# A change to a kernel

A Trainium2 kernel in raw Bass. Each change is traced through the code before it is run; then its result is given, and at the end why.

## The inputs

From the reference program:

~~~python
D_MODEL = 1024
BATCH = 1
SEQ = 256
DEPTH = 1
HEAD_DIM = 64
N_Q_HEADS = 8
N_KV_HEADS = 2
Q_PER_KV = N_Q_HEADS // N_KV_HEADS
ATTN_WIDTH = N_Q_HEADS * HEAD_DIM
KV_WIDTH = N_KV_HEADS * HEAD_DIM
WINDOW = 128
ATT_BLOCK = 128
CHUNK = 128
N_SG_GROUPS = 8
SG_GROUP_DIM = 64
SG_WIDTH = N_SG_GROUPS * SG_GROUP_DIM
SPLIT_SIZES = (ATTN_WIDTH, KV_WIDTH, KV_WIDTH, SG_WIDTH, SG_WIDTH, D_MODEL, D_MODEL)
IN_WIDTH = sum(SPLIT_SIZES)
SPLIT_POINTS = tuple(int(v) for v in np.cumsum(SPLIT_SIZES)[:-1])
N_EXPERTS = 32
TOP_K = 4
D_EXPERT = D_MODEL
SWIGLU_LIMIT = 7.0
SWIGLU_ALPHA = 1.702
MOE_BLOCK = 256
NORM_EPS = 1e-6
kernel_name = 'hybrid_gmlp_swa_sink_moe_block'
_drawn_inputs = setup_inputs
def setup_inputs(seed: int = 0) -> dict:
    key = jax.random.key(seed)
    ks = jax.random.split(key, 28)
    L, D, E, I = DEPTH, D_MODEL, N_EXPERTS, D_EXPERT
    nrm = lambda k, shape, s: jax.random.normal(k, shape, jnp.float32) * s
    gain = lambda k, shape: 1.0 + 0.05 * jax.random.normal(k, shape, jnp.float32)
    return {
        'x': nrm(ks[0], (BATCH, SEQ, D), 1.0),
        'c': nrm(ks[1], (BATCH, D), 1.0),
        'w_mod': nrm(ks[2], (L, D, 6 * D), D ** -0.5),
        'b_mod': nrm(ks[3], (L, 6 * D), 0.02),
        'g_pre_mix': gain(ks[4], (L, D)),
        'g_post_mix': gain(ks[5], (L, D)),
        'w_in': nrm(ks[6], (L, D, IN_WIDTH), D ** -0.5),
        'b_in': nrm(ks[7], (L, IN_WIDTH), 0.02),
        'attn_sinks': nrm(ks[8], (L, N_Q_HEADS), 0.5),
        'sg_ln_g': gain(ks[9], (L, SG_WIDTH)),
        'sg_ln_b': nrm(ks[10], (L, SG_WIDTH), 0.02),
        'sg_w': nrm(ks[11], (L, N_SG_GROUPS, CHUNK, CHUNK), CHUNK ** -0.5),
        'sg_b': gain(ks[12], (L, N_SG_GROUPS, CHUNK)),
        'w_br_attn': nrm(ks[13], (L, ATTN_WIDTH, D), ATTN_WIDTH ** -0.5),
        'w_br_sg': nrm(ks[14], (L, SG_WIDTH, D), SG_WIDTH ** -0.5),
        'w_out': nrm(ks[15], (L, D, D), D ** -0.5),
        'b_out': nrm(ks[16], (L, D), 0.02),
        'g_pre_ffn': gain(ks[17], (L, D)),
        'g_post_ffn': gain(ks[18], (L, D)),
        'w_router': nrm(ks[19], (L, D, E), D ** -0.5),
        'b_router': nrm(ks[20], (L, E), 0.01),
        'w_mlp1': nrm(ks[21], (L, E, D, 2 * I), D ** -0.5),
        'b_mlp1': nrm(ks[22], (L, E, 2 * I), 0.02),
        'w_mlp2': nrm(ks[23], (L, E, I, D), I ** -0.5),
        'b_mlp2': nrm(ks[24], (L, E, D), 0.02),
    }
def setup_inputs(seed=0):
    import zlib
    import numpy as np
    out = dict(_drawn_inputs(seed))
    spreads = {}
    factors = {'b_mlp1': 5.979, 'b_mlp2': 8.0}
    for name, (base, spread) in spreads.items():
        noise = np.random.default_rng([zlib.crc32(name.encode()), seed]).standard_normal(out[name].shape)
        drawn = base * np.exp(spread * noise) if base else spread * noise
        out[name] = __import__('jax').numpy.asarray(drawn.astype(out[name].dtype))
    for name, factor in factors.items():
        out[name] = (out[name] * factor).astype(out[name].dtype)
    return out
~~~

## The kernel

This version passes the check below. Parts that the changes do not touch are left out, as marked.

~~~python
from contextlib import ExitStack
import numpy as np
import concourse.bass as bass
import concourse.mybir as mybir
F32 = mybir.dt.float32
I32 = mybir.dt.int32
ACT = mybir.ActivationFunctionType
ALU = mybir.AluOpType
AX = mybir.AxisListType
P = 128
SEQ, D = 256, 1024
TT = SEQ // P
KT = D // P
# ... lines 14 to 18 left out
HALF = 512
NQ, QW = 4, D // 4
QUARTER = 32
ALPHA, LIMIT, EPS = 1.702, 7.0, 1e-6
SLOTS, PIECE = 6, KT * D
# ... lines 24 to 27 left out
MOD_EARLY, IN_PIECES, MOD_LATE = [0, 1], [2, 4, 6, 8], [3, 5, 7, 9]
# ... lines 29 to 35 left out
def layer_program(nc, t, out):
    ctx = ExitStack()
    with ctx:
        def sb(name, shape, dt=F32):
            return ctx.enter_context(nc.sbuf_tensor(name, shape, dt))
        def sem(name):
            return ctx.enter_context(nc.semaphore(name))
        W = sb("weight_slots", [P, SLOTS, KT, D])
        h2 = sb("h2", [P, TT, D])
        ident = sb("ident", [P, P])
# ... lines 46 to 55 left out
        xg_rows, xgT, gbuf, sig, lbuf, actT, y_sb = (work_sb[:, i, :] for i in range(7))
# ... lines 57 to 78 left out
        yattT, ysgT = fb(4, SEQ), fb(4, SEQ)
# ... lines 80 to 83 left out
        x_sb = fb(TT, D)
        hT = fb(KT, SEQ)
        xn = fb(TT, D)
        at = place[0] - 2 * TT * D
        pT = front[:, at:at + 24 * P].rearrange("p (i q) -> p i q", i=24)
        at = place[0]
# ... lines 90 to 92 left out
        uT = fb(4, SEQ)
        v_sg = fb(TT, SGW)
        wT = fb(GROUPS, P)
        rows = front[:, at:at + 4 * D].rearrange("p (r n) -> p r n", r=4)
        L1 = fb(HEADS, 2 * P)
        at = place[0] - KT * SEQ
# ... lines 99 to 103 left out
        bias_out = fb(D)
        sg_bias = fb(4, P)
# ... lines 106 to 108 left out
        branch = fb(SEQ)
        f_small = fb(320)
        fs = [0]
        def fcols(n):
            fs[0] += n
# ... lines 114 to 121 stand in the diff
        mx = fcols(2 * HEADS).rearrange("p (b h) -> p b h", b=2)
        negm = fcols(2 * HEADS).rearrange("p (b h) -> p b h", b=2)
        den = fcols(2 * HEADS).rearrange("p (b h) -> p b h", b=2)
        sinkp = fcols(2 * HEADS).rearrange("p (b h) -> p b h", b=2)
        stats = fcols(TT * 6).rearrange("p (t c) -> p t c", t=TT)
        mv = fcols(TT * 2).rearrange("p (t c) -> p t c", t=TT)
        ln_rstd = fcols(TT)
# ... lines 129 to 144 left out
        sumsq_f, rstd_f = scols(TT), scols(TT)
        banks = ctx.enter_context(nc.psum_tensor("banks", [P, 8, 512], F32))
        big = banks[:, 4:8, :]
        bigf = big.rearrange("p b n -> p (b n)")
        mod_ps = banks[:, 3, :]
# ... lines 150 to 159 stand in the diff
        x_in, vecs_in, bmod_in, sgw_in, cols_in = map(sem, (
            "x_in", "vecs_in", "bmod_in", "sgw_in", "cols_in"))
        warm_ready = sem("warm_ready")
        consts_ready, masked_w = sem("consts_ready"), sem("masked_w")
        dve_step, act_step, pool_step = sem("dve_step"), sem("act_step"), sem("pool_step")
        sq_ready, xn_ready, xnT_full = sem("sq_ready"), sem("xn_ready"), sem("xnT_full")
        cact_ready, csig_ready = sem("cact_ready"), sem("csig_ready")
        k_swapped = sem("k_swapped")
        root_in, root_out = sem("root_in"), sem("root_out")
        mod_full, mod_ready = sem("mod_full"), sem("mod_ready")
        mod_evac, modT_full, late_in, lgT_full, lgT_ready = map(sem, (
            "mod_evac", "modT_full", "late_in", "lgT_full", "lgT_ready"))
        hT_dve, hT_act = sem("hT_dve"), sem("hT_act")
        z_full, z_evac = sem("z_full"), sem("z_evac")
        scores_full, logits_ready, probs_exp, probs_ready = map(sem, (
            "scores_full", "logits_ready", "probs_exp", "probs_ready"))
        negm_ready, sink_exp = sem("negm_ready"), sem("sink_exp")
        pT_full, pT_evac = sem("pT_full"), sem("pT_evac")
        att_full, att_evac = sem("att_full"), sem("att_evac")
        vsg_biased, vsg_gelu, vsg_ready, v_ready = map(sem, (
            "vsg_biased", "vsg_gelu", "vsg_ready", "v_ready"))
        mix_full, ysg_ready = sem("mix_full"), sem("ysg_ready")
        mod_rows_ready, rowb_full, rowb_evac = map(sem, (
            "mod_rows_ready", "rowb_full", "rowb_evac"))
# ... lines 184 to 190 stand in the diff
        pos_full, gates_ready, gT_full, gT_ready = map(sem, (
            "pos_full", "gates_ready", "gT_full", "gT_ready"))
        order_ready, sums_open = sem("order_ready"), sem("sums_open")
        table_ready, front_done, parked = sem("table_ready"), sem("front_done"), sem("parked")
        sel_ready, gsel_ready, bsel_ready, pool_waits, g_ready, l_ready, gl_ready, act_ready = map(
            sem, ("sel_ready", "gsel_ready", "bsel_ready", "pool_waits", "g_ready", "l_ready",
                  "gl_ready", "act_ready"))
        xg_evac, xgT_ready, gm_ready, sig_ready, actT_ready, res_ready = map(sem, (
            "xg_evac", "xgT_ready", "gm_ready", "sig_ready", "actT_ready", "res_ready"))
# ... lines 200 to 207 stand in the diff
        w_br_attn, w_br_sg = piece(t["w_br_attn"][0]), piece(t["w_br_sg"][0])
        w_out = piece(t["w_out"][0])
        w1 = t["w_mlp1"].rearrange("l e (k p) n -> (l e) p k n", p=P)
        w2 = t["w_mlp2"].rearrange("l e (k p) n -> (l e) p k n", p=P)
        x_dram = t["x"].rearrange("b (t p) n -> p (b t) n", p=P)
        out_dram = out.rearrange("b (t p) n -> p (b t) n", p=P)
        IN_W = t["w_in"].shape[2]
        x1_back = W[:, 0, 0:TT, :]
# ... lines 216 to 222 stand in the diff
        block = ctx.enter_context(nc.Block())
        @block.sync
        def _(sp):
            for n in range(FRONT_PIECES):
# ... lines 227 to 231 left out
                if n in MOD_EARLY:
                    sp.dma_start(W[:, s], w_mod[:, :, n * D:(n + 1) * D]).then_inc(slot_full[s], 16)
                elif n == IN_PIECES[0]:
                    for h in range(2):
                        sp.dma_start(W[:, s, :, h * HALF:(h + 1) * HALF],
                                     w_in[:, :, h * HALF:(h + 1) * HALF]
                                     ).then_inc((slot_full[s], in_rest_full)[h], 16)
                    sp.sem_inc(rest_may_go, 1)
                elif n in IN_PIECES:
                    a = IN_PIECES.index(n) * D
                    b = min(a + D, IN_W)
                    sp.dma_start(W[:, s, :, 0:b - a], w_in[:, :, a:b]).then_inc(slot_full[s], 16)
                elif n in MOD_LATE:
                    a = (MOD_LATE.index(n) + 2) * D
                    sp.dma_start(W[:, s], w_mod[:, :, a:a + D]).then_inc(slot_full[s], 16)
                elif n == BR_PIECE:
                    sp.dma_start(W[:, s, 0:4], w_br_attn).then_inc(slot_full[s], 16)
# ... lines 249 to 254 stand in the diff
                sp.dma_start(W[:, s], w1[e, :, :, 0:D]).then_inc(slot_full[s], 16)
# ... lines 256 to 262 stand in the diff
            sp.dma_start(W[:, 1], w1[0, :, :, D:2 * D]).then_inc(slot_full[1], 16)
# ... lines 264 to 278 stand in the diff
            with sp.Fori(1, EXPERTS // 2) as i:
                for half in range(2):
                    n = sp.value_load(nblk[0:1, bass.ds(2 * i - 2 + half, 1)],
                                      min_val=1, max_val=MAX_BLOCKS)
                    e = sp.value_load(order[0:1, bass.ds(2 * i + half, 1)],
                                      min_val=2, max_val=EXPERTS - 1)
                    sp.reg_add(used, used, n)
                    load(e, half, sp.snap(used))
            n = sp.value_load(nblk[0:1, EXPERTS - 2:EXPERTS - 1], min_val=1, max_val=MAX_BLOCKS)
            sp.reg_add(used, used, n)
# ... lines 289 to 298 stand in the diff
            g.memset(ident[:], 0.0).then_inc(pool_step, 1)
            g.memset(ones, 1.0).then_inc(pool_step, 1)
            pool.wait_ge(pool_step, 2)
            g.affine_select(out=ident[:], in_=ident[:], compare_op=ALU.not_equal, fill=1.0, base=0,
                            pattern=[[-1, P]], channel_multiplier=1).then_inc(consts_ready, 1)
            g.iota(dist, [[-1, 2 * P]], base=P, channel_multiplier=1,
                   allow_small_or_imprecise_dtypes=True).then_inc(pool_step, 1)
            pool.wait_ge(pool_step, 3)
            g.affine_select(out=dist, in_=dist, compare_op=ALU.is_ge, fill=FAR, base=P,
                            pattern=[[-1, 2 * P]], channel_multiplier=1).then_inc(pool_step, 1)
            pool.wait_ge(pool_step, 4)
            g.affine_select(out=dist, in_=dist, compare_op=ALU.is_ge, fill=FAR, base=-1,
# ... lines 311 to 320 left out
            for done in (sel_ready, gsel_ready, bsel_ready):
                pool.sem_inc(done, 1)
# ... lines 323 to 326 left out
            def turns(first, end):
                with pool.Fori(first, end) as i:
# ... lines 329 to 331 left out
                    with pool.Fori(0, n) as c:
# ... lines 333 to 336 left out
                        pool.sem_inc(pool_waits, 1)
# ... lines 338 to 343 left out
                        pool.sem_inc(pool_waits, 1)
# ... lines 345 to 347 left out
                        pool.sem_inc(pool_waits, 1)
                        for m in range(TT):
                            last = g.tensor_tensor(
                                gsel[:, m], sel[:, m:m + 1, :].to_broadcast([P, NQ, BLK]),
                                gates[:, m, bass.ds(e, 1)].unsqueeze(2).to_broadcast([P, NQ, BLK]),
                                ALU.mult)
                        last.then_inc(gsel_ready, 1)
                        pool.wait_ge(l_full, prev)
                        pool.sem_inc(pool_waits, 1)
                        g.tensor_copy(bsel[:], ident[:, bass.ds(4 * e, 4)].unsqueeze(2)
                                      .to_broadcast([P, 4, BLK])).then_inc(bsel_ready, 1)
# ... lines 359 to 361 left out
            turns(2, EXPERTS)
            total = pool.snap(blk)
            pool.wait_ge(gather_full, total)
# ... lines 365 to 370 stand in the diff
            def spread_vector(dst, src, done):
                act.dma_start(dst, src.rearrange("(q n) -> q n", n=QW).unsqueeze(1).to_broadcast(
                    [NQ, QUARTER, QW])).then_inc(done, 16)
# ... lines 374 to 381 left out
            for m in range(TT):
                act.dma_start(x_sb[:, m, :], x_dram[:, m, :]).then_inc(x_in, 16)
# ... lines 384 to 387 left out
            act.sem_inc(early_issued, 1)
            act.wait_ge(rest_may_go, 1)
            for dst, src in ((bias_v, b_in[:, 640:768]), (bias_vsg, b_in[:, 1280:1792]),
                             (ln_g, t["sg_ln_g"]), (ln_b, t["sg_ln_b"]), (bias_out, t["b_out"]),
                             (bias_router, t["b_router"]), (turn_rank, t["rank_of_turn"]), (sink8, t["attn_sinks"])):
                act.dma_start(dst, src.to_broadcast([P, src.shape[1]])).then_inc(cols_in, 16)
            for half in range(2):
                act.dma_start(sg_bias[half * HD:(half + 1) * HD],
                              t["sg_b"].rearrange("l (j h) t -> (l h) j t", h=2)[half:half + 1]
                              .to_broadcast([HD, 4, P])).then_inc(cols_in, 16)
# ... lines 398 to 401 left out
            for i in range(4):
                spread_vector(mod_late[:, i // 2, (i % 2) * QW:(i % 2 + 1) * QW],
                              b_mod[D * (i + 2):D * (i + 3)], late_in)
# ... lines 405 to 409 left out
            s.copy(vecT[:, 0:V_ROWS], banks[:, 0, 0:V_ROWS]).then_inc(z_evac, 1)
            act.wait_ge(z_evac, 1)
            s.activation(csig, vecT[:, V_C:V_C + KT], ACT.Sigmoid).then_inc(csig_ready, 1)
            for m in range(TT):
# ... lines 414 to 422 stand in the diff
                last = s.copy(modT[:, KT * i:KT * (i + 1)].rearrange("p (q j) -> p j q", j=2),
                              mod_ps[:, QW * i:QW * (i + 1)].rearrange(
# ... lines 425 to 428 left out
            for k in range(KT // 2, KT):
                last = s.activation(hT[:, k, :], bigf[:, k * SEQ:(k + 1) * SEQ], ACT.Identity,
                                    bias=modT[:, k:k + 1], scale=A1[:, k:k + 1])
            last.then_inc(hT_act, 1)
            for half in range(2):
                act.wait_ge(z_full, 2 + half)
# ... lines 435 to 437 left out
            def z_tile(r, dst, width, func, bias):
                act.wait_ge(z_full, r + 1)
                src = banks[:, r % 3, 0:width]
                if bias is None:
                    s.copy(dst, src).then_inc(z_evac, 1)
                else:
                    s.activation(dst, src, func, bias=bias).then_inc(z_evac, 1)
# ... lines 445 to 459 left out
            s.copy(kT_swapped[HD:P, :], kT[0:HD, :]).then_inc(k_swapped, 1)
# ... lines 461 to 475 left out
            for r in range(3):
                act.wait_ge(pT_full, r + 1)
                b = 2 * (r % 2)
                s.copy(pT[:, 8 * r:8 * r + 8, :].rearrange("p i q -> p (i q)"),
                       bigf[:, b * 512:(b + 2) * 512]).then_inc(pT_evac, 1)
            act.wait_ge(att_full, 1)
            s.copy(yattT.rearrange("p j s -> p (j s)"), bigf[:, 1024:2048]).then_inc(att_evac, 1)
            for i in range(2):
                act.wait_ge(rowb_full, i + 1)
                act.wait_ge(ysg_ready, 1)
# ... lines 486 to 502 stand in the diff
            act.wait_ge(negtop_ready, 1)
            for m in range(TT):
# ... lines 505 to 507 left out
            s.copy(gT.rearrange("p t q -> p (t q)"),
                   banks[0:EXPERTS, 3, 0:SEQ]).then_inc(gT_ready, 1)
            for done in (xg_evac, xgT_ready, sig_ready, actT_ready):
                act.sem_inc(done, 1)
# ... lines 512 to 514 left out
            def gathered(count, read):
                act.wait_ge(gather_full, count)
                act.wait_ge(xturn_full, read)
                s.copy(xg_rows, bank_x).then_inc(xg_evac, 1)
                act.wait_ge(xturn_full, count)
                act.wait_ge(l_full, read)
                s.copy(xgT, bank_y).then_inc(xgT_ready, 1)
            gathered(2, 1)
            def turns(first, end):
                with act.Fori(first, end) as i:
                    n = act.value_load(nblk[0:1, bass.ds(i, 1)], min_val=1, max_val=MAX_BLOCKS)
                    with act.Fori(0, n) as _c:
# ... lines 527 to 530 left out
                        s.activation(sig, gbuf, ACT.Sigmoid, scale=ALPHA).then_inc(sig_ready, 1)
# ... lines 532 to 534 left out
                        s.copy(gm[:].rearrange("p t q -> p (t q)"), turned_g).then_inc(gm_ready, 1)
                        act.wait_ge(aturn_full, this)
                        act.wait_ge(res_full, prev)
                        s.copy(actT, bank_l).then_inc(actT_ready, 1)
                        act.wait_ge(res_full, this)
                        act.wait_ge(combined, this)
                        s.copy(y_sb, bank_y).then_inc(res_ready, 1)
# ... lines 542 to 545 left out
            total = act.snap(blk)
            act.wait_ge(act_step, 1)
            s.activation(warm, warm, ACT.Sqrt)
            act.wait_ge(combined, total + 1)
            act.wait_ge(reloaded, 16)
            for m in range(TT):
# ... lines 552 to 558 stand in the diff
            steps = [0]
            def link(ins):
                steps[0] += 1
                ins.then_inc(dve_step, 1)
                dve.wait_ge(dve_step, steps[0])
            roots = [0]
            def rstd_of(dst, sq, n):
                link(v.tensor_scalar(dst, sq, 1.0 / n, EPS, ALU.mult, ALU.add))
                v.reciprocal(dst, dst).then_inc(root_in, 1)
                roots[0] += 1
                dve.wait_ge(root_out, roots[0])
# ... lines 570 to 572 left out
            v.tensor_tensor(cact, vecT[:, V_C:V_C + KT], csig, ALU.mult).then_inc(cact_ready, 1)
            dve.wait_ge(sq_ready, TT)
            rstd_of(rstd, sumsq, D)
            for m in range(TT):
                v.tensor_scalar(xn[:, m, :], x_sb[:, m, :], rstd[:, m:m + 1], None,
                                ALU.mult).then_inc(xn_ready, 1)
            dve.wait_ge(mod_full, 2)
            dve.wait_ge(bmod_in, 16 * 2)
            v.tensor_tensor(mod_early, mod_early, mod_ps, ALU.add).then_inc(mod_evac, 1)
            dve.wait_ge(mod_ready, 1)
            v.scalar_tensor_tensor(out=A1, in0=modT[:, 8:16], scalar=1.0,
                                   in1=vecT[:, V_GPREMIX:V_GPREMIX + KT],
                                   op0=ALU.add, op1=ALU.mult).then_inc(mod_ready, 1)
# ... lines 586 to 594 left out
            v.tensor_tensor(v_tok, v_tok, bias_v.unsqueeze(1).to_broadcast([P, TT, P]),
                            ALU.add).then_inc(v_ready, 1)
            def logits(b, L, src, dist_b):
# ... lines 598 to 606 left out
                v.tensor_scalar(negm[:, b, :], mx[:, b, :], -0.125, None,
                                ALU.mult).then_inc(negm_ready, 1)
                dve.wait_ge(negm_ready, 2 * b + 1)
                v.scalar_tensor_tensor(out=sinkp[:, b, :], in0=sink8, scalar=0.125,
                                       in1=negm[:, b, :], op0=ALU.mult,
                                       op1=ALU.add).then_inc(negm_ready, 1)
            def probs(b, L, width):
# ... lines 614 to 617 left out
                v.tensor_tensor(L, L, den[:, b, :].unsqueeze(2).to_broadcast([P, HEADS, width]),
                                ALU.mult).then_inc(probs_ready, 1)
# ... lines 620 to 623 left out
            for m in range(TT):
                v.tensor_tensor(v_sg[:, m, :], v_sg[:, m, :], bias_vsg,
                                ALU.add).then_inc(vsg_biased, 1)
# ... lines 627 to 630 left out
            dve.sem_inc(mod_evac, 1)
            v.tensor_tensor(mod_late[:, 0, 0:QW], mod_late[:, 0, 0:QW], post_rows[:, 0, 0:QW],
                            ALU.mult).then_inc(mod_rows_ready, 1)
            for m in range(TT):
                dve.wait_ge(vsg_gelu, m + 1)
                link(v.bn_stats(stats[:, m, :], v_sg[:, m, :]))
                link(v.bn_aggr(mv[:, m, :], stats[:, m, :]))
            rstd_of(ln_rstd, mv[:, :, 1], 1)
            for m in range(TT):
                link(v.tensor_scalar(v_sg[:, m, :], v_sg[:, m, :], mv[:, m, 0:1],
                                     ln_rstd[:, m:m + 1], ALU.subtract, ALU.mult))
                link(v.tensor_tensor(v_sg[:, m, :], v_sg[:, m, :], ln_g, ALU.mult))
# ... lines 643 to 660 stand in the diff
                    dve.wait_ge(merged_ready, n)
                src = banks[:, n % 3, :]
                v.tensor_tensor(mT[:, n, :], src[:, 0:SEQ], gate_sig[:, n, :],
                                ALU.mult).then_inc(dve_step, 1)
                v.tensor_tensor(branch, src[:, SEQ:2 * SEQ], gate_sig[:, 8 + n, :],
                                ALU.mult).then_inc(dve_step, 1)
                steps[0] += 2
# ... lines 668 to 694 stand in the diff
                            bias_router.unsqueeze(1).to_broadcast([P, TT, EXPERTS]),
                            ALU.add).then_inc(lg_ready, 1)
            dve.wait_ge(lg_ready, 1)
            dve.sem_inc(front_done, 1)
# ... lines 699 to 701 left out
            link(last)
            v.tensor_scalar(negtop, largest[:, :, TOP_K], -1.0, None, ALU.mult).then_inc(negtop_ready, 1)
# ... lines 704 to 714 left out
            v.tensor_tensor(gates[:], gates[:], gsum.unsqueeze(2).to_broadcast(wide),
                            ALU.mult).then_inc(gates_ready, 1)
# ... lines 717 to 746 left out
            dve.sem_inc(order_ready, 1)
            for done in (g_ready, l_ready, gl_ready, act_ready):
                dve.sem_inc(done, 1)
            blk = dve.alloc_register("dve_block")
            dve.reg_mov(blk, 1)
            def turns(first, end):
                with dve.Fori(first, end) as i:
                    n = dve.value_load(nblk[0:1, bass.ds(i, 1)], min_val=1, max_val=MAX_BLOCKS)
                    with dve.Fori(0, n) as _c:
# ... lines 756 to 765 left out
                        v.scalar_tensor_tensor(out=lbuf, in0=lbuf, scalar=1.0, in1=gbuf, op0=ALU.add,
                                               op1=ALU.mult).then_inc(gl_ready, 1)
                        dve.wait_ge(gl_ready, this)
                        dve.wait_ge(sig_ready, this)
                        v.tensor_tensor(lbuf, lbuf, sig, ALU.mult).then_inc(act_ready, 1)
                        dve.reg_add(blk, blk, 1)
# ... lines 772 to 786 stand in the diff
            mm, tr = nc.tensor.matmul, nc.tensor.transpose
            def piece_in(n):
                pe.wait_ge(slot_full[n % FRONT_SLOTS], 16 * (n // FRONT_SLOTS + 1))
                return W[:, n % FRONT_SLOTS]
            pe.wait_ge(consts_ready, 1)
            pe.wait_ge(vecs_in, 16 * 6)
            tr(banks[:, 0, 0:V_ROWS], vec_rows[0:V_ROWS, :],
               ident[0:V_ROWS, 0:V_ROWS]).then_inc(z_full, 1)
            def modulation(i, n):
                w = piece_in(n)
                at = (i % 2) * QW
                for k in range(KT):
                    for q in range(NQ):
                        last = mm(mod_ps[q * QUARTER:(q + 1) * QUARTER, at:at + QW],
                                  cact[:, k:k + 1].to_broadcast([P, QUARTER]),
                                  w[:, k, q * QW:(q + 1) * QW], start=(k == 0),
                                  stop=(k == KT - 1))
                last.then_inc(mod_full, 1)
# ... lines 805 to 847 left out
            def scores(b, width):
# ... lines 849 to 851 left out
                for h in range(HEADS):
                    part = slice((h % 2) * HD, (h % 2 + 1) * HD)
                    keys = kT if h % 2 == h // 4 else kT_swapped
                    at = ((h % 2) * 4 + h // 2) * width
# ... lines 856 to 864 left out
            for m in range(TT):
                b = z_bank(13 + m)
                for k in range(KT):
                    last = mm(b, hT[:, k, m * P:(m + 1) * P], w[:, k, 256:768], start=(k == 0),
                              stop=(k == KT - 1))
                last.then_inc(z_full, 1)
            for j in range(2):
                z_transposed(15 + j, w, slice(768 + j * P, 768 + (j + 1) * P))
            pe.wait_ge(logits_ready, 1)
            scores(1, P)
            modulation(3, MOD_LATE[1])
            w = piece_in(IN_PIECES[2])
            for j in range(8):
                z_transposed(17 + j, w, slice(j * P, (j + 1) * P))
            pe.wait_ge(mod_evac, 2)
            modulation(4, MOD_LATE[2])
# ... lines 881 to 887 stand in the diff
            for r in range(3):
                if r == 0:
                    pe.wait_ge(logits_ready, 2)
# ... lines 891 to 893 left out
                for i in range(8):
                    last = tr(bigf[:, b + i * P:b + (i + 1) * P], tiles[8 * r + i], ident[:])
# ... lines 896 to 898 left out
            for h in range(HEADS):
                vh = slice((h // 4) * HD, (h // 4 + 1) * HD)
                rows_h = slice((h % 2) * HD, (h % 2 + 1) * HD)
                at = 1024 + (h // 2) * SEQ
                mm(bigf[rows_h, at:at + P], v_tok[:, 0, vh], pT[:, h, :], start=True, stop=True)
                for kb in range(2):
                    last = mm(bigf[rows_h, at + P:at + 2 * P], v_tok[:, kb, vh],
# ... lines 906 to 909 left out
            for g in range(GROUPS):
                rows_g = slice((g % 2) * HD, (g % 2 + 1) * HD)
                for m in range(TT):
                    at = (g // 2) * SEQ + m * P
# ... lines 914 to 919 stand in the diff
                    row = slice(q * QUARTER, q * QUARTER + 1)
                    last = mm(big[:, q, :], ones[row, :], mod_late[row, i, :], start=True, stop=True)
                last.then_inc(rowb_full, 1)
            pe.wait_ge(att_evac, 1)
            pe.wait_ge(ysg_ready, 1)
# ... lines 925 to 928 left out
            for n in range(KT):
# ... lines 930 to 934 left out
                for side, src in ((0, yattT), (1, ysgT)):
                    for k in range(4):
                        last = mm(banks[:, n % 3, side * SEQ:(side + 1) * SEQ],
                                  w[:, 4 * side + k, n * P:(n + 1) * P], src[:, k, :],
# ... lines 939 to 941 left out
            pe.wait_ge(merged_ready, KT)
            pe.wait_ge(rowb_evac, 4)
            for m in range(TT):
                for h in range(2):
                    c = slice(h * 512, (h + 1) * 512)
                    for k in range(KT):
                        last = mm(y_ps[:, m, c], mT[:, k, m * P:(m + 1) * P], w[:, k, c],
# ... lines 949 to 962 stand in the diff
            last.then_inc(lgT_full, 1)
            pe.wait_ge(lgT_ready, 1)
            for m in range(TT):
                last = tr(banks[:, 1, m * EXPERTS:(m + 1) * EXPERTS], lgT[:, m * P:(m + 1) * P],
                          ident[0:EXPERTS, 0:EXPERTS])
# ... lines 968 to 989 left out
            for done in (xturn_full, gm_full, g_full, l_full, aturn_full, res_full, combined,
                         gather_full):
                pe.sem_inc(done, 1)
# ... lines 993 to 997 left out
            def gather():
                for m in range(TT):
                    for q in range(NQ):
                        last = mm(bank_x[part[q], :], sel[:, m, :], h2[:, m, cols[q]],
# ... lines 1002 to 1008 left out
                last.then_inc(combined, 1)
            def turn(bank, rows_sb, full):
# ... lines 1011 to 1028 stand in the diff
                pe.wait_ge(gm_ready, prev)
                pe.wait_ge(bsel_ready, this)
                pe.wait_ge(xgT_ready, this)
                pe.wait_ge(slot_full[base], full)
                layer(bank_g, W[:, base], xgT, 0, g_full)
                pe.wait_ge(sel_ready, following)
                gather()
                pe.wait_ge(actT_ready, prev)
                pe.wait_ge(slot_full[base + 1], full)
                layer(bank_l, W[:, base + 1], xgT, 2, l_full)
                pe.wait_ge(res_ready, prev)
                combine(False)
                pe.wait_ge(xg_evac, following)
                turn(bank_y, xg_rows, xturn_full)
                pe.wait_ge(g_ready, this)
                pe.wait_ge(gsel_ready, this)
                for m in range(TT):
                    last = tr(turned_g[:, m * P:(m + 1) * P],
                              gsel[:, m].rearrange("p a s -> p (a s)"), ident[:])
                last.then_inc(gm_full, 1)
                pe.wait_ge(act_ready, this)
                turn(bank_l, lbuf, aturn_full)
# ... lines 1051 to 1057 stand in the diff
            open_sums((2,))
            pe.wait_ge(xg_evac, 2)
            turn(bank_y, xg_rows, xturn_full)
            open_sums((3,)).then_inc(sums_open, 1)
            pe.wait_ge(sums_open, 1)
            def turns(i):
                for half in range(2):
                    n = pe.value_load(nblk[0:1, bass.ds(2 * i + half, 1)], min_val=1,
# ... lines 1066 to 1073 stand in the diff
                turns(i)
            total = pe.snap(blk)
            pe.wait_ge(gm_ready, total)
# ... lines 1077 to 1096 left out
~~~

## The check

Each version is built for the chip and then run in the instruction-level simulator with its race detector on. The run must end, and the outputs must be finite and agree with the reference within bounds. A version can fail by a data race, a semaphore race, a deadlock, NaN or inf, wrong values, a read of memory that it has not written, or a refusal by the build. The simulator fills memory that was never written with NaN and refuses most reads of bytes that still belong to an earlier tile.

## Change 1, to the kernel above

~~~diff
--- before.py
+++ after.py
@@ -114,8 +114,8 @@
             assert fs[0] <= 320
             return f_small[:, fs[0] - n:fs[0]]
         sumsq, rstd = fcols(TT), fcols(TT)
-        sumsq_y, rstd_y = fcols(TT), fcols(TT)
-        sumsq_x1, rstd_x1 = fcols(TT), fcols(TT)
+        sumsq_y, rstd_y = fcols(2 * TT), fcols(TT)
+        sumsq_x1, rstd_x1 = fcols(2 * TT), fcols(TT)
         csig, cact = fcols(KT), fcols(KT)
         A1 = fcols(KT)
         sink8 = fcols(HEADS)
@@ -150,10 +150,12 @@
         bank_g, bank_l, bank_y, bank_x = (banks[:, b, 0:QW] for b in range(4))
         turned_g = bank_g
         y_ps = bigf.rearrange("p (t n) -> p t n", t=TT)
+        h2T_ps = bigf.rearrange("p (t k q) -> p t k q", t=TT, k=KT)
         sums = big.rearrange("p q (t n) -> p q t n", t=TT)
         park = nc.dram_tensor("parked", (P, (TT + 1) * D), F32).ap()
         slot_full = [sem(f"slot_full_{s}") for s in range(SLOTS)]
         br_sg_full = sem("br_sg_full")
+        w2_rest_full = [sem("w2_rest_full_even"), sem("w2_rest_full_odd")]
         distance_ready = sem("distance_ready")
         early_issued, rest_may_go = sem("early_issued"), sem("rest_may_go")
         in_rest_full = sem("in_rest_full")
@@ -184,7 +186,7 @@
         br_full, merged_ready = sem("br_full"), sem("merged_ready")
         y_full, y_biased, ysq_ready = sem("y_full"), sem("y_biased"), sem("ysq_ready")
         x1_ready, x1sq_ready, h2_ready = sem("x1_ready"), sem("x1sq_ready"), sem("h2_ready")
-        h2T_full, h2T_evac = sem("h2T_full"), sem("h2T_evac")
+        h2T_full, h2T_evac, h2T_dve = sem("h2T_full"), sem("h2T_evac"), sem("h2T_dve")
         logits_full, lg_ready = sem("logits_full"), sem("lg_ready")
         negtop_ready, gexp_ready, chosen_ready = map(sem, (
             "negtop_ready", "gexp_ready", "chosen_ready"))
@@ -200,8 +202,8 @@
         gather_full, xturn_full, gm_full, g_full, l_full, aturn_full, res_full, combined = map(
             sem, ("gather_full", "xturn_full", "gm_full", "g_full", "l_full", "aturn_full",
                   "res_full", "combined"))
-        reloaded, fsq_ready, out_ready, out_done = map(sem, (
-            "reloaded", "fsq_ready", "out_ready", "out_done"))
+        reloaded, fsq_ready, normed, first_out_ready, out_ready, out_done = map(sem, (
+            "reloaded", "fsq_ready", "normed", "first_out_ready", "out_ready", "out_done"))
         def piece(w):
             return w.rearrange("(k p) n -> p k n", p=P)
         w_mod, w_in = piece(t["w_mod"][0]), piece(t["w_in"][0])
@@ -216,7 +218,6 @@
         row_back = W[:, 0, TT, :]
         y_out = W[:, 1, 0:TT, :]
         fsq_scratch = W[:, 1, TT:2 * TT, :]
-        sq_scratch = hT.rearrange("p k s -> p (k s)").rearrange("p (t n) -> p t n", t=TT)
         piece_done = [(mod_full, 1), (mod_full, 2), (z_full, 11), (mod_full, 3), (z_full, 17),
                       (mod_full, 4), (z_full, 25), (mod_full, 5), (z_full, 31), (mod_full, 6),
                       (br_full, KT), (y_full, 2 * TT)]
@@ -249,6 +250,10 @@
                     sp.dma_start(W[:, s, 4:8], w_br_sg).then_inc(br_sg_full, 16)
                 else:
                     sp.dma_start(W[:, s], w_out).then_inc(slot_full[s], 16)
+            def load_w2(e, half):
+                for rows_half, done in ((slice(0, 4), slot_full[3 * half + 2]),
+                                        (slice(4, 8), w2_rest_full[half])):
+                    sp.dma_start(W[:, 3 * half + 2, rows_half], w2[e, :, rows_half]).then_inc(done, 16)
             def load(e, half, value):
                 s = 3 * half
                 sp.wait_ge(g_full, value)
@@ -256,7 +261,7 @@
                 sp.wait_ge(l_full, value)
                 sp.dma_start(W[:, s + 1], w1[e, :, :, D:2 * D]).then_inc(slot_full[s + 1], 16)
                 sp.wait_ge(res_full, value)
-                sp.dma_start(W[:, s + 2], w2[e]).then_inc(slot_full[s + 2], 16)
+                load_w2(e, half)
             sp.wait_ge(*piece_done[FRONT_PIECES - 3])
             sp.dma_start(W[:, 0], w1[0, :, :, 0:D]).then_inc(slot_full[0], 16)
             sp.wait_ge(*piece_done[FRONT_PIECES - 2])
@@ -264,15 +269,15 @@
             sp.wait_ge(merged_ready, KT)
             sp.dma_start(W[:, 3], w1[1, :, :, 0:D]).then_inc(slot_full[3], 16)
             sp.wait_ge(*piece_done[FRONT_PIECES - 1])
-            sp.dma_start(W[:, 2], w2[0]).then_inc(slot_full[2], 16)
-            sp.wait_ge(x1_ready, TT)
+            load_w2(0, 0)
+            sp.wait_ge(x1_ready, 2 * TT)
             sp.dma_start(park[:, 0:TT * D], x_sb.rearrange("p t n -> p (t n)")).then_inc(parked, 16)
             sp.wait_ge(rowb_evac, 4)
             sp.dma_start(park[:, TT * D:(TT + 1) * D], rows[:, 3, :]).then_inc(parked, 16)
             sp.wait_ge(parked, 32)
             sp.wait_ge(front_done, 1)
             sp.dma_start(W[:, 4], w1[1, :, :, D:2 * D]).then_inc(slot_full[4], 16)
-            sp.dma_start(W[:, 5], w2[1]).then_inc(slot_full[5], 16)
+            load_w2(1, 1)
             sp.wait_ge(order_ready, 1)
             used = sp.alloc_register("blocks_used")
             sp.reg_mov(used, 1)
@@ -289,10 +294,13 @@
             sp.wait_ge(g_full, sp.snap(used))
             sp.dma_start(W[:, 0, 0:TT + 1, :].rearrange("p k n -> p (k n)"),
                          park).then_inc(reloaded, 16)
-            for m in range(TT):
-                sp.wait_ge(out_ready, m + 1)
-                sp.dma_start(out_dram[:, m, :], y_out[:, m, :]).then_inc(out_done, 16)
-            sp.wait_ge(out_done, 16 * TT)
+            sp.wait_ge(first_out_ready, 1)
+            sp.dma_start(out_dram[:, 0, :], y_out[:, 0, :]).then_inc(out_done, 16)
+            for h in range(2):
+                c = slice(h * HALF, (h + 1) * HALF)
+                sp.wait_ge(out_ready, h + 1)
+                sp.dma_start(out_dram[:, 1, c], y_out[:, 1, c]).then_inc(out_done, 16)
+            sp.wait_ge(out_done, 16 * 3)
         @block.gpsimd
         def _(pool):
             g = nc.gpsimd
@@ -365,6 +373,11 @@
             pool.wait_ge(gsel_ready, total)
             pool.sem_inc(pool_waits, 1)
             g.memset(sel[:], 0.0).then_inc(sel_ready, 1)
+            pool.wait_ge(normed, 1)
+            pool.wait_ge(reloaded, 16)
+            pool.sem_inc(pool_waits, 1)
+            g.tensor_tensor(y_out[:, 0, :], y_out[:, 0, :], x1_back[:, 0, :],
+                            ALU.add).then_inc(first_out_ready, 1)
         @block.scalar
         def _(act):
             s = nc.scalar
@@ -414,9 +427,9 @@
                 act.wait_ge(x_in, 16 * TT)
                 s.activation(xn[:, m, :], x_sb[:, m, :], ACT.Square,
                              accum_out=sumsq[:, m:m + 1]).then_inc(sq_ready, 1)
-            def root(n, dst):
+            def root(n, dst, scale=1.0):
                 act.wait_ge(root_in, n + 1)
-                s.activation(dst, dst, ACT.Sqrt).then_inc(root_out, 1)
+                s.activation(dst, dst, ACT.Sqrt, scale=float(scale)).then_inc(root_out, 1)
             root(0, rstd)
             act.wait_ge(modT_full, 1)
             for i in range(2):
@@ -486,17 +499,25 @@
                 for j, r in enumerate(((0, 2), (1, 3))[i]):
                     s.copy(rows[:, r, :].rearrange("p (q n) -> p q n", q=NQ),
                            big[:, :, j * QW:(j + 1) * QW]).then_inc(rowb_evac, 1)
-            for m in range(TT):
-                act.wait_ge(y_biased, 2 * m + 2)
-                s.activation(sq_scratch[:, m, :], xn[:, m, :], ACT.Square,
-                             accum_out=sumsq_y[:, m:m + 1]).then_inc(ysq_ready, 1)
-                root(2 + 2 * m, rstd_y[:, m:m + 1])
-                act.wait_ge(x1_ready, m + 1)
-                s.activation(sq_scratch[:, m, :], x_sb[:, m, :], ACT.Square,
-                             accum_out=sumsq_x1[:, m:m + 1]).then_inc(x1sq_ready, 1)
-                root(3 + 2 * m, rstd_x1[:, m:m + 1])
-            act.wait_ge(h2T_full, 1)
-            s.copy(hT.rearrange("p k s -> p (k s)"), bigf).then_inc(h2T_evac, 1)
+            def squares(src, m, sums_of, ready, scratch, done):
+                for h in range(2):
+                    c = slice(h * HALF, (h + 1) * HALF)
+                    act.wait_ge(ready, 2 * m + h + 1)
+                    s.activation(scratch[:, m, c], src[:, m, c], ACT.Square,
+                                 accum_out=sums_of[:, 2 * m + h:2 * m + h + 1]).then_inc(done, 1)
+            def h2T_quarter(i):
+                act.wait_ge(h2T_full, i + 1)
+                m, k = i // 2, slice(4 * (i % 2), 4 * (i % 2) + 4)
+                s.copy(hT[:, k, m * P:(m + 1) * P], h2T_ps[:, m, k, :]).then_inc(h2T_evac, 1)
+            for m in range(TT):
+                squares(xn, m, sumsq_y, y_biased, h2, ysq_ready)
+                root(2 + 2 * m, rstd_y[:, m:m + 1], D)
+                if m == TT - 1:
+                    h2T_quarter(0)
+                    h2T_quarter(1)
+                squares(x_sb, m, sumsq_x1, x1_ready, xn, x1sq_ready)
+                root(3 + 2 * m, rstd_x1[:, m:m + 1], D)
+            h2T_quarter(2)
             s.activation(warm, warm, ACT.Exp).then_inc(act_step, 1)
             act.wait_ge(lgT_full, 1)
             s.copy(lgT, banks[0:EXPERTS, 0, 0:SEQ]).then_inc(lgT_ready, 1)
@@ -552,7 +573,7 @@
                 s.activation(fsq_scratch[:, m, :].rearrange("p (q n) -> p q n", q=NQ),
                              sums[:, :, m, :], ACT.Square,
                              accum_out=sumsq_f[:, m:m + 1]).then_inc(fsq_ready, 1)
-            root(6, rstd_f)
+                root(6 + m, rstd_f[:, m:m + 1])
         @block.vector
         def _(dve):
             v = nc.vector
@@ -643,18 +664,18 @@
                 v.tensor_tensor(v_sg[:, m, :], v_sg[:, m, :], ln_b, ALU.add).then_inc(vsg_ready, 1)
             probs(0, L1, 2 * P)
             probs(1, L0, P)
+            dve.wait_ge(mix_full, 1)
+            link(v.tensor_tensor(
+                ysgT.rearrange("p j (b q) -> p j b q", b=2),
+                bigf[:, 0:1024].rearrange("p (j b q) -> p j b q", j=4, b=2),
+                sg_bias.unsqueeze(2).to_broadcast([P, 4, 2, P]), ALU.add))
+            v.tensor_tensor(ysgT, ysgT, uT, ALU.mult).then_inc(ysg_ready, 1)
             dve.wait_ge(mod_full, 6)
             link(v.tensor_tensor(mod_late[:, 1, :], mod_late[:, 1, :], mod_ps, ALU.add))
             v.scalar_tensor_tensor(out=mod_late[:, 1, 0:QW], in0=mod_late[:, 1, 0:QW], scalar=1.0,
                                    in1=post_rows[:, 1, 0:QW], op0=ALU.add, op1=ALU.mult)
             v.tensor_tensor(mod_late[:, 1, QW:2 * QW], mod_late[:, 1, QW:2 * QW],
                             post_rows[:, 1, QW:2 * QW], ALU.mult).then_inc(mod_rows_ready, 1)
-            dve.wait_ge(mix_full, 1)
-            link(v.tensor_tensor(
-                ysgT.rearrange("p j (b q) -> p j b q", b=2),
-                bigf[:, 0:1024].rearrange("p (j b q) -> p j b q", j=4, b=2),
-                sg_bias.unsqueeze(2).to_broadcast([P, 4, 2, P]), ALU.add))
-            v.tensor_tensor(ysgT, ysgT, uT, ALU.mult).then_inc(ysg_ready, 1)
             for n in range(KT):
                 dve.wait_ge(br_full, n + 1)
                 if n:
@@ -668,27 +689,43 @@
                 dve.wait_ge(dve_step, steps[0])
                 v.tensor_tensor(mT[:, n, :], mT[:, n, :], branch, ALU.add).then_inc(merged_ready, 1)
             dve.wait_ge(rowb_evac, 4)
-            for m in range(TT):
-                one = slice(m, m + 1)
-                for h in range(2):
+            def mark(ins):
+                steps[0] += 1
+                ins.then_inc(dve_step, 1)
+                return steps[0]
+            def rstd_of_halves(dst, sq):
+                link(v.scalar_tensor_tensor(out=dst, in0=sq[:, 0:1], scalar=D * EPS, in1=sq[:, 1:2],
+                                            op0=ALU.add, op1=ALU.add))
+                v.reciprocal(dst, dst).then_inc(root_in, 1)
+                roots[0] += 1
+                dve.wait_ge(root_out, roots[0])
+            halves = [slice(h * HALF, (h + 1) * HALF) for h in range(2)]
+            for m in range(TT):
+                one, two = slice(m, m + 1), slice(2 * m, 2 * m + 2)
+                for h, c in enumerate(halves):
                     dve.wait_ge(y_full, 2 * m + h + 1)
-                    c = slice(h * 512, (h + 1) * 512)
                     v.tensor_tensor(xn[:, m, c], y_ps[:, m, c], bias_out[:, c],
                                     ALU.add).then_inc(y_biased, 1)
-                dve.wait_ge(ysq_ready, m + 1)
-                rstd_of(rstd_y[:, one], sumsq_y[:, one], D)
-                link(v.scalar_tensor_tensor(out=xn[:, m, :], in0=xn[:, m, :],
-                                            scalar=rstd_y[:, one], in1=rows[:, 0, :],
-                                            op0=ALU.mult, op1=ALU.mult))
-                v.tensor_tensor(x_sb[:, m, :], x_sb[:, m, :], xn[:, m, :],
-                                ALU.add).then_inc(x1_ready, 1)
-                dve.wait_ge(x1sq_ready, m + 1)
-                rstd_of(rstd_x1[:, one], sumsq_x1[:, one], D)
-                link(v.scalar_tensor_tensor(out=h2[:, m, :], in0=x_sb[:, m, :],
-                                            scalar=rstd_x1[:, one], in1=rows[:, 1, :],
-                                            op0=ALU.mult, op1=ALU.mult))
-                v.tensor_tensor(h2[:, m, :], h2[:, m, :], rows[:, 2, :],
-                                ALU.add).then_inc(h2_ready, 1)
+                dve.wait_ge(ysq_ready, 2 * m + 2)
+                rstd_of_halves(rstd_y[:, one], sumsq_y[:, two])
+                at = [mark(v.scalar_tensor_tensor(out=xn[:, m, c], in0=xn[:, m, c],
+                                                  scalar=rstd_y[:, one], in1=rows[:, 0, c],
+                                                  op0=ALU.mult, op1=ALU.mult)) for c in halves]
+                for h, c in enumerate(halves):
+                    dve.wait_ge(dve_step, at[h])
+                    v.tensor_tensor(x_sb[:, m, c], x_sb[:, m, c], xn[:, m, c],
+                                    ALU.add).then_inc(x1_ready, 1)
+                dve.wait_ge(x1sq_ready, 2 * m + 2)
+                rstd_of_halves(rstd_x1[:, one], sumsq_x1[:, two])
+                at = [mark(v.scalar_tensor_tensor(out=h2[:, m, c], in0=x_sb[:, m, c],
+                                                  scalar=rstd_x1[:, one], in1=rows[:, 1, c],
+                                                  op0=ALU.mult, op1=ALU.mult)) for c in halves]
+                for h, c in enumerate(halves):
+                    dve.wait_ge(dve_step, at[h])
+                    v.tensor_tensor(h2[:, m, c], h2[:, m, c], rows[:, 2, c],
+                                    ALU.add).then_inc(h2_ready, 1)
+            dve.wait_ge(h2T_full, 4)
+            v.tensor_copy(hT[:, 4:8, P:2 * P], h2T_ps[:, 1, 4:8, :]).then_inc(h2T_dve, 1)
             dve.wait_ge(logits_full, 1)
             lg = padded[:, :, 0:EXPERTS]
             v.tensor_tensor(lg, banks[:, 1, 0:TT * EXPERTS].rearrange("p (t e) -> p t e", t=TT),
@@ -772,15 +809,17 @@
             turns(0, 2)
             dve.wait_ge(order_ready, 1)
             turns(2, EXPERTS)
-            dve.wait_ge(fsq_ready, TT)
-            rstd_of(rstd_f, sumsq_f, D)
-            dve.wait_ge(reloaded, 16)
-            for m in range(TT):
-                link(v.scalar_tensor_tensor(
+            for m in range(TT):
+                dve.wait_ge(fsq_ready, m + 1)
+                rstd_of(rstd_f[:, m:m + 1], sumsq_f[:, m:m + 1], D)
+                dve.wait_ge(reloaded, 16)
+                v.scalar_tensor_tensor(
                     out=y_out[:, m, :].rearrange("p (q n) -> p q n", q=NQ), in0=sums[:, :, m, :],
                     scalar=rstd_f[:, m:m + 1], in1=row_back.rearrange("p (q n) -> p q n", q=NQ),
-                    op0=ALU.mult, op1=ALU.mult))
-                v.tensor_tensor(y_out[:, m, :], y_out[:, m, :], x1_back[:, m, :],
+                    op0=ALU.mult, op1=ALU.mult).then_inc(normed, 1)
+            dve.wait_ge(normed, TT)
+            for c in halves:
+                v.tensor_tensor(y_out[:, TT - 1, c], y_out[:, TT - 1, c], x1_back[:, TT - 1, c],
                                 ALU.add).then_inc(out_ready, 1)
         @block.tensor
         def _(pe):
@@ -881,7 +920,6 @@
             w = piece_in(IN_PIECES[3])
             for j in range(6):
                 z_transposed(25 + j, w, slice(j * P, (j + 1) * P))
-            modulation(5, MOD_LATE[3])
             pe.wait_ge(probs_ready, 2)
             tiles = [L0[:, h, :] for h in range(HEADS)] + [
                 L1[:, h, kb * P:(kb + 1) * P] for h in range(HEADS) for kb in range(2)]
@@ -914,6 +952,7 @@
                     last = mm(bigf[rows_g, at:at + P], v_sg[:, m, g * HD:(g + 1) * HD], wT[:, g, :],
                               start=True, stop=True)
             last.then_inc(mix_full, 1)
+            modulation(5, MOD_LATE[3])
             def spread_over_partitions(i):
                 pe.wait_ge(mod_rows_ready, i + 1)
                 for q in range(NQ):
@@ -949,14 +988,13 @@
                                   start=(k == 0), stop=(k == KT - 1))
                     last.then_inc(y_full, 1)
             for m in range(TT):
-                if m == 0:
-                    pe.wait_ge(y_biased, 2 * TT)
-                pe.wait_ge(h2_ready, m + 1)
-                for k in range(KT):
-                    last = tr(bigf[:, k * SEQ + m * P:k * SEQ + (m + 1) * P],
-                              h2[:, m, k * P:(k + 1) * P], ident[:])
-            last.then_inc(h2T_full, 1)
-            pe.wait_ge(h2T_evac, 1)
+                for h in range(2):
+                    pe.wait_ge(h2_ready, 2 * m + h + 1)
+                    for k in range(4 * h, 4 * h + 4):
+                        last = tr(h2T_ps[:, m, k, :], h2[:, m, k * P:(k + 1) * P], ident[:])
+                    last.then_inc(h2T_full, 1)
+            pe.wait_ge(h2T_evac, 3)
+            pe.wait_ge(h2T_dve, 1)
             for k in range(KT):
                 last = mm(banks[0:EXPERTS, 0, 0:SEQ], wr[:, k, :], hT[:, k, :], start=(k == 0),
                           stop=(k == KT - 1))
@@ -1011,18 +1049,20 @@
                 for j in range(2):
                     last = tr(bank[:, j * P:(j + 1) * P], rows_sb[:, j * P:(j + 1) * P], ident[:])
                 last.then_inc(full, 1)
-            def layer(bank, w, turned, bias_row, full):
+            def layer(bank, w, turned, bias_row, full, rest=None):
                 if bias_row is not None:
                     for q in range(NQ):
                         mm(bank[part[q], :], bsel[:, bias_row + q // 2, :],
                            b1q[:, (q % 2) * QW:(q % 2 + 1) * QW], start=True, stop=False)
                 for k in range(KT):
+                    if k == 4 and rest is not None:
+                        pe.wait_ge(*rest)
                     at = (k % 2) * P + (k // 2) * BLK
                     for q in range(NQ):
                         last = mm(bank[part[q], :], turned[:, at:at + BLK], w[:, k, cols[q]],
                                   start=(bias_row is None and k == 0), stop=(k == KT - 1))
                 last.then_inc(full, 1)
-            def expert_block(base, full):
+            def expert_block(base, full, full_rest):
                 prev = pe.snap(blk)
                 this = pe.snap(prev + 1)
                 following = pe.snap(prev + 2)
@@ -1051,7 +1091,8 @@
                 pe.wait_ge(actT_ready, this)
                 pe.wait_ge(xgT_ready, following)
                 pe.wait_ge(slot_full[base + 2], full)
-                layer(bank_y, W[:, base + 2], actT, None, res_full)
+                layer(bank_y, W[:, base + 2], actT, None, res_full,
+                      (w2_rest_full[base // 3], full_rest))
                 pe.reg_add(blk, blk, 1)
             pe.wait_ge(sel_ready, 2)
             gather()
@@ -1066,8 +1107,9 @@
                                       max_val=MAX_BLOCKS)
                     first = FRONT_PIECES // FRONT_SLOTS + 1 if half == 0 else 1
                     full = pe.snap(16 * i + 16 * first)
+                    full_rest = pe.snap(16 * i + 16)
                     with pe.Fori(0, n) as _c:
-                        expert_block(3 * half, full)
+                        expert_block(3 * half, full, full_rest)
             turns(0)
             pe.wait_ge(order_ready, 1)
             with pe.Fori(1, EXPERTS // 2) as i:
~~~

### Trace

1. Hunks in diff order.
   - `sumsq_y` and `sumsq_x1` grow to 4 columns.
   - New view `h2T_ps`. New semaphores `w2_rest_full[2]`, `h2T_dve`, `normed`, `first_out_ready`. `sq_scratch` is dropped.
   - SP: w2 loads become two DMAs, `x1_ready` is awaited at 4, and the output leaves in three DMAs.
   - Pool: adds `x1_back[:, 0]` to `y_out[:, 0]`.
   - ACT: `root` takes a scale, squares run by halves into `h2` and `xn`, `hT` is filled by quarters, `root(6 + m)` sits inside the last loop.
   - DVE: the ysg ops come before the late modulation rows, the norms run by halves, DVE copies one `hT` quarter, the tail runs per m.
   - PE: `modulation(5)` moves after mixing, transposes run by quarter, `layer` takes a `rest` wait.

2. Small columns. Growth is 4 columns under `assert fs[0] <= 320`. The printed `fcols` calls sum to 4+12+16+8+8+64+12+4+2 = 130. Lines 129 to 144 are left out, so the total cannot be formed.

3. w2 split. `load_w2(0, 0)` brings `w2_rest_full[0]` to 16, and the load at i=1 brings it to 32. PE waits for `full_rest` = 16*i+16: 16 at i=0, 32 at i=1, 256 at i=15. The odd semaphore counts the same way. Rows 0:4 are covered by `slot_full[base + 2]` and rows 4:8 by the wait at `k == 4`. Could a reload overwrite rows still in use? SP waits for `res_full` before it, and that increment follows all eight k. Each semaphore has only one DMA in flight, as the Trainium skill advises.

4. Moved `modulation(5)`. It writes bank 3 columns 256:512. Piece 9 is loaded after `(z_full, 25)`, and `W[:, 0]` is reused only at `(mod_full, 6)`. DVE now waits for `mix_full`, then `mod_full` 6; PE issues them in that order, so no cycle appears.

5. Moved ysg ops. `ysg_ready` no longer implies that DVE has read `post_rows[:, 1]`. Could ACT's first `rows` copy, gated by `rowb_full` 1 and `ysg_ready` 1, overwrite `post_rows`? `rows` starts at `at` and spans 4096 columns of `front`. Its printed neighbours there are `uT`, `v_sg` and `wT`, which `ysg_ready` covers, `v_sg` and `wT` through `mix_full`. The line placing `post_rows` is left out, so nothing is claimed.

6. Halved norms, m=0.
   - DVE makes `y_biased` 1 and 2. ACT squares each half into `h2[:, 0, c]`, with columns 0 and 1 of `sumsq_y`.
   - DVE waits for `ysq_ready` 2, forms s0+s1+D*EPS and takes the reciprocal. ACT takes sqrt with scale D, giving sqrt(D/(sum+D*EPS)), the old value.
   - `link` stands between the sum and the reciprocal.
   - `at[h]` waits on `dve_step` order the multiply before the add.
   - ACT overwrites `xn[:, 0, c]` only after `x1_ready` h+1, which follows DVE's read of that half.
   - DVE writes `h2[:, 0]` after `ysq_ready` 2, so the scratch write is finished.
   - At m=1 the values are 3 and 4, columns 2 and 3, on disjoint rows.

7. Root counts. Roots 0 and 1 come first, then 2, 3, 4, 5, then 6 and 7. ACT waits for `root_in` n+1 each time, and DVE counts the same list `roots`. At m=1 ACT needs `h2T_full` 2 before the x1 squares; PE needs `h2_ready` 2 for that, which DVE gave at m=0. No deadlock.

8. Transpose banks. `h2T_ps` puts (m, half) in bank 4+2m+h. The removed `y_biased` wait: PE writes banks 4 and 5 after `h2_ready` 1, hence after `y_biased` 2, while DVE may read only banks 6 and 7. ACT reads bank 6 after `h2T_full` 3 while PE writes bank 7; DVE reads bank 7 after 4. Quarters 0, 1, 2 come from ACT and 3 from DVE. Before the logits PE waits for `h2T_evac` 3 and `h2T_dve` 1, so `hT` is complete.

9. Parking. `x1_ready` 2*TT = 4 matches four increments. `front_done` follows `lg_ready`, which follows the logits and both `hT` writers.

10. Tail, m=0. ACT squares `sums[:, :, 0, :]`, increments `fsq_ready` to 1, and stops in `root(6)`. DVE passes `fsq_ready` 1, does the affine step and reciprocal, and waits for `root_out` 7. ACT's sqrt increments `root_out` to 7. `reloaded` 16 had already been awaited by ACT, so it holds nobody here.

11. What runs next? DVE starts the `scalar_tensor_tensor` with `in0=sums[:, :, 0, :]`. ACT goes to m=1 and starts Square on `sums[:, :, 1, :]`. `sums` is `big` split as `(t n)` inside each q, so both m lie in each of banks 4 to 7: m=0 in columns 0:256, m=1 in 256:512. Both instructions span all 128 partitions.

12. Is there a line that orders the two? ACT's m=1 Square needs nothing after its own sqrt. DVE's m=0 op waits only for `fsq_ready` 1, `root_out` 7 and `reloaded` 16. The old code had `dve.wait_ge(fsq_ready, TT)` first, which kept DVE out of these banks until ACT had finished both reads. That wait went away. Both engines are released by the same sqrt and sweep q=0..3 from bank 4 upward. The skill's PSUM page says a ScalarE read and a VectorE read in one bank and quadrant at once collide, even at disjoint columns, and that readers get wrong data. This is an unordered bank conflict on the ordinary schedule.

13. Remaining tail. Pool adds SBUF operands only, after `normed` 1 and `reloaded` 16. DVE's m=1 add waits for `normed` 2. Output DMAs follow `first_out_ready`, then `out_ready` 1 and 2; `out_done` reaches 48 = 16*3. `halves` is defined earlier in the same function. These places hold.

14. Weighing. The one fault followed to its end is the overlap of ACT's m=1 Square with DVE's m=0 normalisation in banks 4 to 7. It has no overlapping bytes and both sides read, so a detector looking only for writes would let it pass; that is the main doubt. By the bank rule the forecast is a PSUM bank conflict in the tail.

Verdict before the run: it fails with a data race (chance of passing: 36 in 100).

### Result

The version failed with a data race.

~~~text
PsumBankConflict: PSUM bank conflict (core 0): DVE READ(banks) and the earlier Activation READ(banks) both use PSUM bank 4, partitions 0-31, and nothing orders them: the earlier instruction is Activation instruction #423 and engine DVE is only synchronized with Activation instructions through #422.
Prior Instruction I-769 : ACT Activation out=[dt.float32@weight_slots_set+11264:[[49152, 128], [1, 1024]], dt.float32@small_set+351:[[456, 128], [1, 1]]] in=[dt.float32@banks_set+2304:[[4096, 128], [512, 4], [1, 256]], 0, 1, 0] func=ActivationFunctionType.Square  update:S[fsq_ready]++1
Current Instruction I-1152 : DVE TensorScalarPtr wait:S[reloaded]>=16 out=[dt.float32@weight_slots_set+8192:[[49152, 128], [1, 1024]]] in=[dt.float32@banks_set+2048:[[4096, 128], [512, 4], [1, 256]], dt.float32@small_set+352:[[456, 128], [1, 1]], dt.float32@weight_slots_set+2048:[[49152, 128], [1, 1024]]] op0=AluOpType.mult reverse0=False op1=AluOpType.mult reverse1=False apply_transpose=False is_tensor_scalar_addr=False is_scalar_tensor_tensor=True is_tensor_tensor_scan=False negate_second_output=False  update:S[normed]++1
~~~

## Trying a fix

Steps 11 and 12 found it: I-769, Activation #423, is the `m=1` Square at `banks_set+2304`; I-1152 is DVE's `m=0` normalisation at `banks_set+2048`; #422 is the sqrt of `root(6)`. A `fsq_ready` wait for `TT` after `rstd_of` orders them; before it, `root(6)` would deadlock.

~~~diff
--- before.py
+++ after.py
@@ -813,4 +813,5 @@
                 dve.wait_ge(fsq_ready, m + 1)
                 rstd_of(rstd_f[:, m:m + 1], sumsq_f[:, m:m + 1], D)
+                dve.wait_ge(fsq_ready, TT)
                 dve.wait_ge(reloaded, 16)
                 v.scalar_tensor_tensor(
~~~

After `root(6)` ACT runs the second Square without needing DVE, so `fsq_ready` reaches 2 and DVE then reads banks 4 to 7 alone. `root(7)` touches no PSUM, and its `root_in` 8 comes after the new wait, so no cycle forms. The count never exceeds `TT`. The remaining risk is a fault hidden in the short rest of the tail: Pool's add through `normed`, or the three output DMAs; both counts agree. Chance of passing: 90 in 100.

The patched version passed the check.

The run confirms that the added `dve.wait_ge(fsq_ready, TT)` cures the conflict, on the simulator; the patched version was not run on a chip. It gives up the overlap of DVE's first normalisation with ACT's second Square, the pair that shares banks. The root for each m, the split output and Pool's add stay. In the second iteration the new wait repeats `fsq_ready` 2.

## Why change 1 failed

The rule is in the Trainium skill's PSUM page: two engines may not use one bank and quadrant unordered, reads included. Before the change, one wait for both Squares, ahead of any DVE read of `sums`, protected these lines. A chip would be harmed if the reads overlap in time, which is likely because the same sqrt releases both engines; the page reports `PSUM_COLLISION` and wrong data for a ScalarE read with a VectorE read.

The trace in hindsight. The forecast was right, and steps 11 and 12 decided it. The recounts hold: 130 columns, `full_rest` 16, 32 and 256, roots 6 and 7, `out_done` 48. Step 2 could not total the columns, step 4's load of piece 9 and reuse of `W[:, 0]` lean on the left-out slot count and load waits, and step 5 left `post_rows` open because its placement is not printed. The message settles step 14's doubt, since the checker does report read against read. The patched version keeps the edits of steps 2 to 9, so the check found nothing against them, the space total and `post_rows` included; no run tested them one by one.

To carry over. When work over PSUM is split so that one engine starts on part m while another still reads or writes part m+1, check whether the parts share a bank and quadrant; disjoint columns and two reads still need an order.
